# Attention scores for two maps issued together, causal mask moved from the TensorEngine to a fused VectorE add-and-max, and MLA heads processed in pairs

A Trainium2 kernel in Tile, reviewed for correctness before it was run.

## The reference

~~~python
import math
import jax, jax.numpy as jnp
from jax import lax
import numpy as np
D_MODEL = 2048
BATCH = 1
SEQ = 256
DEPTH = 1
MIX_WIDTH = D_MODEL
MLA_V = 128
MLA_HEADS = (MIX_WIDTH // 2) // MLA_V
MLA_NOPE = 128
MLA_ROPE = 64
MLA_QK = MLA_NOPE + MLA_ROPE
Q_LORA = D_MODEL // 4
KV_LORA = D_MODEL // 4
DIFF_V = 128
DIFF_HEADS = (MIX_WIDTH - MLA_HEADS * MLA_V) // DIFF_V
DIFF_QK = 64
DIFF_ROT = DIFF_QK // 4
ROPE_THETA = 500000.0
D_FF = -(-8 * D_MODEL // (3 * 256)) * 256
Q_BLOCK = 128
EPS = 1e-6
IN_SPLITS = (Q_LORA, KV_LORA, MLA_ROPE,
             DIFF_HEADS * 2 * DIFF_QK, DIFF_HEADS * 2 * DIFF_QK, DIFF_HEADS * DIFF_V)
IN_COLS = sum(IN_SPLITS)
kernel_name = "hybrid_mla_diffattn_parallel_heads"
def rmsnorm(x, g):
    xf = x.astype(jnp.float32)
    y = xf * lax.rsqrt(jnp.mean(xf * xf, axis=-1, keepdims=True) + EPS)
    return (y * g.astype(jnp.float32)).astype(x.dtype)
def rope(x, pos):
    r = x.shape[-1]
    half = r // 2
    freqs = 1.0 / (ROPE_THETA ** (jnp.arange(0, r, 2, dtype=jnp.float32) / r))
    ang = pos.astype(jnp.float32)[:, None] * freqs[None, :]
    extra = x.ndim - 3
    ang = ang.reshape((1, ang.shape[0]) + (1,) * extra + (half,))
    cos, sin = jnp.cos(ang), jnp.sin(ang)
    xf = x.astype(jnp.float32)
    x1, x2 = xf[..., :half], xf[..., half:]
    out = jnp.concatenate([x1 * cos - x2 * sin, x2 * cos + x1 * sin], axis=-1)
    return out.astype(x.dtype)
def causal_mask(i, seq):
    qpos = i * Q_BLOCK + jnp.arange(Q_BLOCK)
    return jnp.arange(seq)[None, :] <= qpos[:, None]
def mla_attend(q, k, v):
    B, H, S, D = q.shape
    nb = S // Q_BLOCK
    scale = 1.0 / math.sqrt(D)
    qb = q.reshape(B, H, nb, Q_BLOCK, D).transpose(2, 0, 1, 3, 4)
    def one_block(args):
        qi, i = args
        s = jnp.einsum('bhqd,bhkd->bhqk', qi, k).astype(jnp.float32) * scale
        s = jnp.where(causal_mask(i, S)[None, None], s, -jnp.inf)
        p = jax.nn.softmax(s, axis=-1)
        return jnp.einsum('bhqk,bhkd->bhqd', p.astype(v.dtype), v)
    out = lax.map(one_block, (qb, jnp.arange(nb)))
    return out.transpose(1, 0, 3, 2, 4).reshape(B, S, H, v.shape[-1])
def diff_attend(q, k, v, lam):
    B, H, _, S, D = q.shape
    nb = S // Q_BLOCK
    scale = 1.0 / math.sqrt(D)
    qb = q.reshape(B, H, 2, nb, Q_BLOCK, D).transpose(3, 0, 1, 2, 4, 5)
    def one_block(args):
        qi, i = args
        s = jnp.einsum('bhcqd,bhckd->bhcqk', qi, k).astype(jnp.float32) * scale
        s = jnp.where(causal_mask(i, S)[None, None, None], s, -jnp.inf)
        p = jax.nn.softmax(s, axis=-1)
        a = p[:, :, 0] - lam * p[:, :, 1]
        return jnp.einsum('bhqk,bhkd->bhqd', a.astype(v.dtype), v)
    out = lax.map(one_block, (qb, jnp.arange(nb)))
    return out.transpose(1, 0, 3, 2, 4).reshape(B, S, H, v.shape[-1])
def setup_inputs(seed: int = 0) -> dict:
    key = jax.random.key(seed)
    ks = jax.random.split(key, 24)
    f = jnp.float32
    def nrm(k, shape, fan_in):
        return jax.random.normal(k, shape, f) * (fan_in ** -0.5)
    def gain(k, n):
        return 1.0 + 0.02 * jax.random.normal(k, (DEPTH, n), f)
    return {
        "x": jax.random.normal(ks[0], (BATCH, SEQ, D_MODEL), f),
        "attn_norm": gain(ks[1], D_MODEL),
        "w_in": nrm(ks[2], (DEPTH, D_MODEL, IN_COLS), D_MODEL),
        "q_latent_norm": gain(ks[3], Q_LORA),
        "w_q_up": nrm(ks[4], (DEPTH, Q_LORA, MLA_HEADS * MLA_QK), Q_LORA),
        "kv_latent_norm": gain(ks[5], KV_LORA),
        "w_kv_up": nrm(ks[6], (DEPTH, KV_LORA, MLA_HEADS * (MLA_NOPE + MLA_V)), KV_LORA),
        "mla_q_norm": gain(ks[7], MLA_QK),
        "mla_k_norm": gain(ks[8], MLA_QK),
        "mla_out_norm": gain(ks[9], MLA_V),
        "diff_q_norm": gain(ks[10], DIFF_QK),
        "diff_k_norm": gain(ks[11], DIFF_QK),
        "lambda_q1": 0.1 * jax.random.normal(ks[12], (DEPTH, DIFF_QK), f),
        "lambda_k1": 0.1 * jax.random.normal(ks[13], (DEPTH, DIFF_QK), f),
        "lambda_q2": 0.1 * jax.random.normal(ks[14], (DEPTH, DIFF_QK), f),
        "lambda_k2": 0.1 * jax.random.normal(ks[15], (DEPTH, DIFF_QK), f),
        "diff_out_norm": gain(ks[16], DIFF_V),
        "w_o": nrm(ks[17], (DEPTH, MIX_WIDTH, D_MODEL), MIX_WIDTH),
        "ffn_norm": gain(ks[18], D_MODEL),
        "w_gate": nrm(ks[19], (DEPTH, D_MODEL, D_FF), D_MODEL),
        "w_up": nrm(ks[20], (DEPTH, D_MODEL, D_FF), D_MODEL),
        "w_down": nrm(ks[21], (DEPTH, D_FF, D_MODEL), D_FF),
    }
def reference(x, attn_norm, w_in, q_latent_norm, w_q_up, kv_latent_norm, w_kv_up,
              mla_q_norm, mla_k_norm, mla_out_norm, diff_q_norm, diff_k_norm,
              lambda_q1, lambda_k1, lambda_q2, lambda_k2, diff_out_norm, w_o,
              ffn_norm, w_gate, w_up, w_down):
    B, S, _ = x.shape
    pos = jnp.arange(S, dtype=jnp.int32)
    offs = list(np.cumsum(IN_SPLITS)[:-1])
    for l in range(DEPTH):
        lambda_init = 0.8 - 0.6 * math.exp(-0.3 * l)
        h = rmsnorm(x, attn_norm[l])
        proj = h @ w_in[l]
        c_q, c_kv, k_pe, dq, dk, dv = jnp.split(proj, offs, axis=-1)
        q = (rmsnorm(c_q, q_latent_norm[l]) @ w_q_up[l]).reshape(B, S, MLA_HEADS, MLA_QK)
        kv = (rmsnorm(c_kv, kv_latent_norm[l]) @ w_kv_up[l]).reshape(
            B, S, MLA_HEADS, MLA_NOPE + MLA_V)
        k_nope, v_mla = kv[..., :MLA_NOPE], kv[..., MLA_NOPE:]
        k_pe = jnp.broadcast_to(k_pe[:, :, None, :], (B, S, MLA_HEADS, MLA_ROPE))
        k = jnp.concatenate([k_nope, k_pe], axis=-1)
        q = rmsnorm(q, mla_q_norm[l])
        k = rmsnorm(k, mla_k_norm[l])
        q = jnp.concatenate([q[..., :MLA_NOPE], rope(q[..., MLA_NOPE:], pos)], axis=-1)
        k = jnp.concatenate([k[..., :MLA_NOPE], rope(k[..., MLA_NOPE:], pos)], axis=-1)
        o_mla = mla_attend(q.transpose(0, 2, 1, 3), k.transpose(0, 2, 1, 3),
                           v_mla.transpose(0, 2, 1, 3))
        o_mla = rmsnorm(o_mla, mla_out_norm[l]).reshape(B, S, MLA_HEADS * MLA_V)
        dq = rmsnorm(dq.reshape(B, S, DIFF_HEADS, 2, DIFF_QK), diff_q_norm[l])
        dk = rmsnorm(dk.reshape(B, S, DIFF_HEADS, 2, DIFF_QK), diff_k_norm[l])
        dq = jnp.concatenate([rope(dq[..., :DIFF_ROT], pos), dq[..., DIFF_ROT:]], axis=-1)
        dk = jnp.concatenate([rope(dk[..., :DIFF_ROT], pos), dk[..., DIFF_ROT:]], axis=-1)
        lam = (jnp.exp(jnp.sum(lambda_q1[l].astype(jnp.float32) * lambda_k1[l].astype(jnp.float32)))
               - jnp.exp(jnp.sum(lambda_q2[l].astype(jnp.float32) * lambda_k2[l].astype(jnp.float32)))
               + lambda_init)
        dv = dv.reshape(B, S, DIFF_HEADS, DIFF_V).transpose(0, 2, 1, 3)
        o_diff = diff_attend(dq.transpose(0, 2, 3, 1, 4), dk.transpose(0, 2, 3, 1, 4), dv, lam)
        o_diff = (rmsnorm(o_diff, diff_out_norm[l]) * (1.0 - lambda_init)).astype(x.dtype)
        o_diff = o_diff.reshape(B, S, DIFF_HEADS * DIFF_V)
        x = x + jnp.concatenate([o_mla, o_diff], axis=-1) @ w_o[l]
        h = rmsnorm(x, ffn_norm[l])
        x = x + (jax.nn.silu(h @ w_gate[l]) * (h @ w_up[l])) @ w_down[l]
    return x
_drawn_inputs = setup_inputs
def setup_inputs(seed=0):
    import zlib
    import numpy as np
    out = dict(_drawn_inputs(seed))
    spreads = {}
    factors = {'q_latent_norm': 5.683,
     'kv_latent_norm': 3.675,
     'mla_q_norm': 5.163,
     'mla_k_norm': 5.074,
     'mla_out_norm': 4.485,
     'diff_q_norm': 5.651,
     'diff_k_norm': 6.211,
     'lambda_q2': 8.0,
     'diff_out_norm': 6.033,
     'ffn_norm': 4.86}
    for name, (base, spread) in spreads.items():
        noise = np.random.default_rng([zlib.crc32(name.encode()), seed]).standard_normal(out[name].shape)
        drawn = base * np.exp(spread * noise) if base else spread * noise
        out[name] = __import__('jax').numpy.asarray(drawn.astype(out[name].dtype))
    for name, factor in factors.items():
        out[name] = (out[name] * factor).astype(out[name].dtype)
    return out
~~~

## The kernel before

This version passed the check below.

~~~python
import math
from contextlib import ExitStack
import numpy as np
import concourse.bass as bass
import concourse.tile as tile
from concourse import mybir
F32 = mybir.dt.float32
F32R = mybir.dt.float32r
BF16 = mybir.dt.bfloat16
AF = mybir.ActivationFunctionType
ALU = mybir.AluOpType
AX = mybir.AxisListType
P = 128
S = 256
NT = S // P
D = 2048
DFF = 5632
H = 8
NOPE, ROPE, QK = 128, 64, 192
LORA = 512
DQK, DROT = 64, 16
THETA = 500000.0
EPS = 1e-6
LAMBDA_INIT = 0.8 - 0.6 * math.exp(-0.3 * 0)
NEG = -1e38
FFN_COLS = [1024, 1024, 1024, 1024, 1024, 512]
FFN_PARTS = [[0, 1], [2, 3], [4, 5]]
GROUPS = {"ckv": (D, 576), "cq": (D, 512), "dq": (D, 1024), "dk": (D, 1024), "dv": (D, 1024)}
GROUPS |= {"kup": (LORA, 1024), "vup": (LORA, 1024), "qn": (LORA, 1024), "qr": (LORA, 512)}
GROUPS |= {"o0": (D, 1024), "o1": (D, 1024)}
for _g, _c in enumerate(FFN_COLS):
    GROUPS[f"gate{_g}"] = (D, _c)
    GROUPS[f"up{_g}"] = (D, _c)
for _p, _gs in enumerate(FFN_PARTS):
    for _n in range(2):
        GROUPS[f"down{_p}{_n}"] = (sum(FFN_COLS[g] for g in _gs), 1024)
def blocks_of(cols):
    n = -(-cols // 512)
    return [(i * (cols // n), cols // n) for i in range(n)]
GC = {}
_at = 0
for _name, _n in [
    ("ffn", 16), ("qlat", 4), ("kvlat", 4), ("mq", 1), ("mk", 1), ("mout", 1), ("dout", 1),
    ("dq", 1), ("dk", 1), ("mqr", 64), ("mkr", 64), ("dqr", 16), ("dkr", 16),
    ("lq1", 64), ("lk1", 64), ("lq2", 64), ("lk2", 64),
]:
    GC[_name] = (_at, _at + _n)
    _at += _n
NG = _at
CC = {}
_at = 0
for _name, _n in [("id", 128), ("mask", 128), ("cm", 128), ("sm", 128), ("cd", 32), ("sd", 32), ("m16", 1), ("n16", 1)]:
    CC[_name] = (_at, _at + _n)
    _at += _n
NCST = _at
def body(ctx, tc, a):
    nc = tc.nc
    act, dve, pool, pe = nc.scalar, nc.vector, nc.gpsimd, nc.tensor
    const = ctx.enter_context(tc.tile_pool(name="const", bufs=1))
    wraw = ctx.enter_context(tc.tile_pool(name="wraw", bufs=3))
    wsp = ctx.enter_context(tc.tile_pool(name="wsp", bufs=4))
    outer = ctx.enter_context(tc.tile_pool(name="outer", bufs=1))
    small = ctx.enter_context(tc.tile_pool(name="small", bufs=4))
    ps = ctx.enter_context(tc.tile_pool(name="ps", bufs=1, space=bass.MemoryType.PSUM))
    G = const.tile([P, NG], F32, name="G")
    cst = const.tile([P, NCST], F32, name="cst")
    def g(name, i=None):
        lo, hi = GC[name]
        return G[:, lo:hi] if i is None else G[:, lo + i : lo + i + 1]
    def c(name):
        lo, hi = CC[name]
        return cst[:, lo:hi]
    ident = c("id")
    rot = [0]
    def acc_tile(wide):
        tag, n = "acc", 4
        if wide:
            if rot[0] % 6 >= 4:
                tag, n = "sc", 2
            rot[0] += 1
        return ps.tile([P, 512], F32, name="acc", tag=tag, bufs=n)
    def tr_tile():
        return ps.tile([P, 512], F32, name="tr", tag="tr", bufs=2)
    def sc_tile():
        return ps.tile([P, 512], F32, name="sc", tag="sc", bufs=2)
    def stream(name, lhs, evac, bg=(), wide=False, pre=None, by=None, defer=False, last=False):
        k, cols = GROUPS[name]
        blocks = blocks_of(cols)
        src = a["w_" + name].rearrange("(t p) f -> t p f", p=P)
        nkc = k // P
        acc = [[acc_tile(wide) for _ in blocks] for _ in range(NT)]
        bg = list(bg)
        slots = NT * (by or nkc)
        done = [0]
        def chunk(parts, tts, blks):
            for tt in tts:
                for kc, hi, lo in parts:
                    xh, xl = lhs(kc, tt)
                    for b0, bn in blks:
                        o = acc[tt][b0 // bn][:, :bn]
                        pe.matmul(o, lhsT=xh, rhs=hi[:, b0 : b0 + bn], start=kc == 0, stop=False)
                        pe.matmul(o, lhsT=xh, rhs=lo[:, b0 : b0 + bn], start=False, stop=False)
                    for b0, bn in blks:
                        o = acc[tt][b0 // bn][:, :bn]
                        pe.matmul(o, lhsT=xl, rhs=hi[:, b0 : b0 + bn], start=False, stop=kc == nkc - 1)
                    upto = len(bg) * min(NT * kc + tt + 1, slots) // slots
                    while done[0] < upto:
                        bg[done[0]]()
                        done[0] += 1
        for t in range(nkc // 2):
            if pre:
                pre(t)
            raw = wraw.tile([P, 2, 1024], F32, name="raw")
            parts = [slice(0, 1), slice(1, 2)] if pre and t == 0 else [slice(0, 2)]
            for j in parts:
                nc.sync.dma_start(out=raw[:, j, :cols], in_=src[t].rearrange("p (j f) -> p j f", j=2)[:, j])
            parts = []
            for j in range(2):
                hi = wsp.tile([P, 1024], F32R, name="whi")
                lo = wsp.tile([P, 1024], F32R, name="wlo")
                act.copy(out=hi[:, :cols], in_=raw[:, j, :cols])
                dve.tensor_tensor(
                    out=lo[:, :cols], in0=raw[:, j, :cols], in1=hi[:, :cols].bitcast(F32), op=ALU.subtract
                )
                parts.append((2 * t + j, hi, lo))
                if not (last and t == nkc // 2 - 1):
                    chunk(parts, range(NT), blocks)
                    parts = []
            for tt in range(NT if parts else 0):
                for b in range(len(blocks)):
                    chunk(parts, [tt], [blocks[b]])
                    evac(tt, b, *blocks[b], acc[tt][b][:, : blocks[b][1]])
        if last:
            return None
        def finish():
            for tt in range(NT):
                for b, (b0, bn) in enumerate(blocks):
                    evac(tt, b, b0, bn, acc[tt][b][:, :bn])
        if defer:
            return finish
        finish()
    def rstd_of(ss, n, r):
        shape = list(r.shape)
        dve.tensor_scalar(out=ss, in0=ss, scalar1=1.0 / n, scalar2=EPS, op0=ALU.mult, op1=ALU.add)
        e = neghalf
        for d in shape[1:-1]:
            e = e.unsqueeze(1)
        pool.tensor_tensor(out=r, in0=ss, in1=e.to_broadcast(shape), op=ALU.pow)
        return r
    def rstd_tile(name, shape):
        return small.tile(shape, F32, name=name, tag=name, bufs=1)
    def nop():
        pass
    flip = [0]
    def copy(out, in_, scale=None):
        flip[0] ^= 1
        if flip[0]:
            act.activation(out=out, in_=in_, func=AF.Copy, scale=1.0 if scale is None else scale)
        elif scale is None:
            dve.tensor_copy(out=out, in_=in_)
        else:
            dve.tensor_scalar(out=out, in0=in_, scalar1=scale, scalar2=None, op0=ALU.mult)
    def split(hi, lo, in_, gain):
        act.activation(out=hi, in_=in_, func=AF.Copy, scale=gain)
        dve.scalar_tensor_tensor(
            out=lo, in0=in_, scalar=gain, in1=hi.bitcast(F32), op0=ALU.mult, op1=ALU.subtract
        )
    neghalf = const.tile([P, 1], F32, name="neghalf")
    pool.memset(neghalf, -0.5)
    warm = const.tile([P, 1], F32, name="warm")
    act.activation(out=warm, in_=neghalf, func=AF.Exp)
    zeros = wsp.tile([P, 512], BF16, name="zeros", tag="wlo")
    dve.memset(zeros, 0.0)
    idle = tr_tile()
    for _ in range(10):
        pe.matmul(idle, lhsT=zeros[:, :P], rhs=zeros, start=True, stop=True)
    A = ExitStack()
    att = A.enter_context(tc.tile_pool(name="att", bufs=1))
    def nat8(name):
        return att.tile([P, NT, 1024], F32, name=name, tag="nat8", bufs=3)
    def nat4(name):
        return att.tile([P, NT, 512], F32, name=name, tag="nat4", bufs=2)
    def squares():
        return att.tile([P, 512], F32, name="sq", tag="sq", bufs=2)
    xth = [outer.tile([P, 8, S], F32R, name=f"xth{i}", tag=f"xth{i}") for i in range(2)]
    xtl = [outer.tile([P, 8, S], F32R, name=f"xtl{i}", tag=f"xtl{i}") for i in range(2)]
    x01 = att.tile([P, 16 + 512], F32, name="x01", tag="nat8", bufs=3)
    def x_piece(t):
        r = x01 if t == 0 else att.tile([P, 2 * S], F32, name="xraw", tag="nat4", bufs=2)
        if t == 0:
            nc.sync.dma_start(out=x01, in_=a["xT"][:, : 16 + 512])
        else:
            nc.scalar.dma_start(out=r, in_=a["xT"][:, 16 + t * 512 : 16 + (t + 1) * 512])
        if t == 2:
            nc.scalar.dma_start(out=G, in_=a["G"])
        r = r[:, -2 * S :].rearrange("p (c s) -> p c s", s=S)
        for j in range(2):
            kc = 2 * t + j
            split(xth[kc // 8][:, kc % 8], xtl[kc // 8][:, kc % 8], r[:, j], x01[:, kc : kc + 1])
    def x_lhs(kc, tt):
        sl = slice(tt * P, (tt + 1) * P)
        return xth[kc // 8][:, kc % 8, sl], xtl[kc // 8][:, kc % 8, sl]
    x_v = a["x"].rearrange("(t p) d -> p t d", p=P)
    rx = small.tile([P, NT], F32, name="rx", bufs=1)
    ssx4 = small.tile([P, NT, 2], F32, name="ssx4", bufs=1)
    def x_stat(q):
        def f():
            xn = nat8("xn")
            nc.scalar.dma_start(out=xn, in_=x_v[:, :, q * 1024 : (q + 1) * 1024])
            for tt in range(NT):
                junk = att.tile([P, 1024], BF16, name="junk", tag="sq", bufs=2)
                act.activation(out=junk, in_=xn[:, tt], func=AF.Square, accum_out=ssx4[:, tt, q : q + 1])
        return f
    def x_rstd():
        ssx = small.tile([P, NT], F32, name="ssx", bufs=1)
        dve.tensor_reduce(out=ssx, in_=ssx4, axis=AX.X, op=ALU.add)
        rstd_of(ssx, D, rx)
    ident_bf = const.tile([P, P], BF16, name="ident_bf")
    mask_bf = const.tile([P, P], BF16, name="mask_bf")
    gqk = const.tile([P, 1], F32, name="gqk")
    gd = const.tile([P, 1], F32, name="gd")
    dout = const.tile([P, 1], F32, name="dout")
    neglam = const.tile([P, 1], F32, name="neglam")
    tabs = {}
    def make_constants():
        nc.scalar.dma_start(out=cst, in_=a["cst"])
        dve.tensor_copy(out=ident_bf, in_=c("id"))
        dve.tensor_copy(out=mask_bf, in_=c("mask"))
        dve.tensor_tensor(out=gqk, in0=g("mq"), in1=g("mk"), op=ALU.mult)
        dve.tensor_tensor(out=gd, in0=g("dq"), in1=g("dk"), op=ALU.mult)
        dve.tensor_scalar(out=gd, in0=gd, scalar1=c("m16"), scalar2=c("n16"), op0=ALU.mult, op1=ALU.add)
        dve.tensor_scalar(
            out=dout, in0=g("dout"), scalar1=1.0 - LAMBDA_INIT, scalar2=None, op0=ALU.mult
        )
        lp = small.tile([P, 2, 64], F32, name="lp", bufs=1)
        dve.tensor_tensor(out=lp[:, 0], in0=g("lq1"), in1=g("lk1"), op=ALU.mult)
        dve.tensor_tensor(out=lp[:, 1], in0=g("lq2"), in1=g("lk2"), op=ALU.mult)
        ls = small.tile([P, 2], F32, name="ls", bufs=1)
        dve.tensor_reduce(out=ls, in_=lp, axis=AX.X, op=ALU.add)
        le = small.tile([P, 2], F32, name="le", bufs=1)
        act.activation(out=le, in_=ls, func=AF.Exp)
        dve.tensor_tensor(out=neglam, in0=le[:, 1:2], in1=le[:, 0:1], op=ALU.subtract)
        dve.tensor_scalar(out=neglam, in0=neglam, scalar1=-LAMBDA_INIT, scalar2=None, op0=ALU.add)
    def make_tables(*names):
        def f():
            for name in names:
                make_table(name)
        def make_table(name):
            gain, r = name + "r", ROPE if name[0] == "m" else DROT
            cn, sn = "c" + name[0], "s" + name[0]
            h = r // 2
            C = const.tile([P, NT, r], F32, name="C" + name)
            T = const.tile([P, NT, r], F32, name="T" + name)
            cv, sv = (c(n).rearrange("p (t r) -> p t r", r=r) for n in (cn, sn))
            gg = g(gain).unsqueeze(1)
            dve.tensor_tensor(out=C, in0=cv, in1=gg.to_broadcast([P, NT, r]), op=ALU.mult)
            dve.tensor_tensor(
                out=T[:, :, :h], in0=sv[:, :, :h], in1=gg[:, :, h:].to_broadcast([P, NT, h]), op=ALU.mult
            )
            dve.tensor_tensor(
                out=T[:, :, h:], in0=sv[:, :, h:], in1=gg[:, :, :h].to_broadcast([P, NT, h]), op=ALU.mult
            )
            tabs[name] = (C, T)
        return f
    def rope(x, name, tt, n, r):
        C, T = tabs[name]
        h = r // 2
        t1, t2 = (squares()[:, : n * r].rearrange("p (n r) -> p n r", r=r) for _ in range(2))
        dve.tensor_tensor(out=t1, in0=x, in1=C[:, tt].unsqueeze(1).to_broadcast([P, n, r]), op=ALU.mult)
        dve.tensor_tensor(
            out=t2[:, :, :h], in0=x[:, :, h:], in1=T[:, tt, :h].unsqueeze(1).to_broadcast([P, n, h]), op=ALU.mult
        )
        dve.tensor_tensor(
            out=t2[:, :, h:], in0=x[:, :, :h], in1=T[:, tt, h:].unsqueeze(1).to_broadcast([P, n, h]), op=ALU.mult
        )
        dve.tensor_tensor(out=x, in0=t1, in1=t2, op=ALU.add)
    def sumsq(out, x, n):
        w = x.shape[-1]
        parts = -(-w // 512)
        w, n = w // parts, n // parts
        for i in range(parts):
            sq = squares()
            act.activation(out=sq[:, :w], in_=x[:, i * w : (i + 1) * w], func=AF.Square)
            dve.tensor_reduce(
                out=out[:, i * n : (i + 1) * n],
                in_=sq[:, :w].rearrange("p (n d) -> p n d", n=n),
                axis=AX.X,
                op=ALU.add,
            )
    ckvn = nat8("ckvn")
    cqn = nat4("cqn")
    def evac_scaled(dst, r):
        def f(tt, b, b0, bn, acc):
            copy(dst[:, tt, b0 : b0 + bn], acc, r[:, tt : tt + 1])
        return f
    lat = {}
    def latent(name, x, gain):
        ss = small.tile([P, NT], F32, name="ss" + name, bufs=1)
        T = outer.tile([P, 2, 4, S], F32R, name="T" + name, tag="T" + name)
        def stat():
            for tt in range(NT):
                sq = squares()
                act.activation(out=sq[:, :LORA], in_=x[:, tt, :LORA], func=AF.Square, accum_out=ss[:, tt : tt + 1])
            lat[name] = (T, rstd_of(ss, LORA, rstd_tile("r" + name, [P, NT])))
        def tr(i):
            def f():
                t = tr_tile().rearrange("p (j s) -> p j s", j=2)
                for j in range(2):
                    for tt in range(NT):
                        cc = 2 * i + j
                        pe.transpose(
                            out=t[:, j, tt * P : (tt + 1) * P], in_=x[:, tt, cc * P : (cc + 1) * P], identity=ident
                        )
                for j in range(2):
                    cc = 2 * i + j
                    split(T[:, 0, cc], T[:, 1, cc], t[:, j], g(gain, cc))
            return f
        return [stat, tr(0), tr(1)]
    def lat_lhs(name):
        def f(kc, tt):
            T = lat[name][0]
            sl = slice(tt * P, (tt + 1) * P)
            return T[:, 0, kc, sl], T[:, 1, kc, sl]
        return f
    kr = att.tile([P, NT, ROPE], F32, name="kr")
    sskp = small.tile([P, NT], F32, name="sskp", bufs=1)
    def kpe():
        for tt in range(NT):
            sq = squares()
            act.activation(
                out=sq[:, :ROPE], in_=ckvn[:, tt, LORA : LORA + ROPE], func=AF.Square, accum_out=sskp[:, tt : tt + 1]
            )
            dve.tensor_copy(out=kr[:, tt], in_=ckvn[:, tt, LORA : LORA + ROPE])
            rope(kr[:, tt : tt + 1], "mk", tt, 1, ROPE)
    evac_ckv = stream("ckv", x_lhs, evac_scaled(ckvn, rx), pre=x_piece, wide=True, defer=True)
    stream("cq", x_lhs, evac_scaled(cqn, rx), wide=True, bg=[x_stat(0), x_stat(1), make_constants, x_rstd, evac_ckv, *latent("ckv", ckvn, "kvlat"), make_tables("mk"), kpe])
    kn, vn = nat8("kn"), att.tile([P, NT, 1024], F32, name="vn")
    qn, qr = nat8("qn"), nat4("qr")
    k8 = nat4("k8")
    qTn = att.tile([P, H, S], F32, name="qTn")
    qTr = att.tile([P, H // 2, S], F32, name="qTr")
    kTn = att.tile([P, H, S], F32, name="kTn")
    kTr = att.tile([P, H // 2, S], F32, name="kTr")
    def late(f):
        return lambda *z: f()(*z)
    def heads_T(dst, x, gain, i):
        def f():
            t = tr_tile().rearrange("p (j s) -> p j s", j=2)
            for j in range(2):
                for tt in range(NT):
                    hh = 2 * i + j
                    pe.transpose(
                        out=t[:, j, tt * P : (tt + 1) * P], in_=x[:, tt, hh * P : (hh + 1) * P], identity=ident
                    )
            copy(dst[:, 2 * i : 2 * i + 2], t, gain)
        return f
    def k_prep():
        rk = {}
        def stat(tt):
            def f():
                ss = small.tile([P, H], F32, name="ssk")
                sumsq(ss, kn[:, tt], H)
                dve.tensor_scalar(out=ss, in0=ss, scalar1=sskp[:, tt : tt + 1], scalar2=None, op0=ALU.add)
                rk[tt] = rstd_of(ss, QK, rstd_tile(f"rk{tt}", [P, H]))
            return f
        def scale(tt):
            def f():
                r = rk[tt]
                v = kn[:, tt].rearrange("p (h d) -> p h d", h=H)
                dve.tensor_tensor(out=v, in0=v, in1=r.unsqueeze(2).to_broadcast([P, H, NOPE]), op=ALU.mult)
                dve.tensor_tensor(
                    out=k8[:, tt].rearrange("p (h d) -> p h d", h=H),
                    in0=kr[:, tt].unsqueeze(1).to_broadcast([P, H, ROPE]),
                    in1=r.unsqueeze(2).to_broadcast([P, H, ROPE]),
                    op=ALU.mult,
                )
            return f
        return [
            stat(0), stat(1), scale(0), scale(1), *[heads_T(kTn, kn, None, i) for i in range(4)],
            *[heads_T(kTr, k8, None, i) for i in range(2)],
        ]
    sq_mla = [None, None]
    ssq = [None, None]
    def q_prep():
        def stat0(tt):
            def f():
                ssq[tt] = small.tile([P, H], F32, name=f"ssq{tt}", bufs=1)
                sumsq(ssq[tt], qn[:, tt], H)
            return f
        def stat(tt):
            def f():
                ss = ssq[tt]
                s2 = small.tile([P, H], F32, name="ssq2")
                sumsq(s2, qr[:, tt], H)
                dve.tensor_tensor(out=ss, in0=ss, in1=s2, op=ALU.add)
                sq_mla[tt] = rstd_of(ss, QK, rstd_tile(f"rq{tt}", [P, H]))
            return f
        def turn(tt):
            def f():
                r = sq_mla[tt]
                dve.tensor_scalar(out=r, in0=r, scalar1=QK**-0.5, scalar2=None, op0=ALU.mult)
                rope(qr[:, tt].rearrange("p (h d) -> p h d", h=H), "mq", tt, H, ROPE)
            return f
        return [
            stat0(0), stat0(1), stat(0), stat(1), turn(0), turn(1), *[heads_T(qTn, qn, gqk, i) for i in range(4)],
            *[heads_T(qTr, qr, None, i) for i in range(2)],
        ]
    kp, qp = k_prep(), q_prep()
    stream("kup", lat_lhs("ckv"), late(lambda: evac_scaled(kn, lat["ckv"][1])), wide=True, bg=latent("cq", cqn, "qlat"))
    stream("vup", lat_lhs("ckv"), late(lambda: evac_scaled(vn, lat["ckv"][1])), wide=True, bg=[nop, kp[0], kp[1], nop])
    stream("qn", lat_lhs("cq"), late(lambda: evac_scaled(qn, lat["cq"][1])), wide=True, bg=[kp[2], make_tables("mq", "dq", "dk"), kp[3], nop, *kp[4:8]])
    stream("qr", lat_lhs("cq"), late(lambda: evac_scaled(qr, lat["cq"][1])), wide=True, bg=[*qp[:2], *kp[8:]])
    oth = {}
    otl = {}
    sums = {n: att.tile([P, NT, H], F32, name="sums" + n) for n in ("m", "d")}
    onat = {}
    def scores(t, mms):
        for qb in range(NT):
            n = P * (qb + 1)
            o = t[:, P * qb : P * qb + n]
            last = o[:, n - P :]
            for i, (qt, kt) in enumerate(mms):
                pe.matmul(o, lhsT=qt[:, qb * P : (qb + 1) * P], rhs=kt[:, :n], start=i == 0, stop=False)
            pe.matmul(last, lhsT=ident_bf, rhs=mask_bf, start=False, stop=True)
    def softmax(t, scale, out, total):
        m = small.tile([P, NT], F32, name="m", bufs=6)
        for qb in range(NT):
            dve.tensor_reduce(
                out=m[:, qb : qb + 1], in_=t[:, P * qb : P * (2 * qb + 1)], axis=AX.X, op=ALU.max
            )
        b = small.tile([P, NT], F32, name="b", bufs=6)
        for qb in range(NT):
            dve.tensor_scalar(
                out=b[:, qb : qb + 1], in0=m[:, qb : qb + 1], scalar1=scale[qb], scalar2=-1.0, op0=ALU.mult, op1=ALU.mult
            )
        for qb in range(NT):
            sl = slice(P * qb, P * (2 * qb + 1))
            act.activation(
                out=out[:, sl], in_=t[:, sl], func=AF.Exp, bias=b[:, qb : qb + 1], scale=scale[qb], accum_out=total[qb]
            )
    def transposed(p, dst):
        t = tr_tile()
        for i in range(3):
            pe.transpose(out=t[:, i * P : (i + 1) * P], in_=p[:, i * P : (i + 1) * P], identity=ident)
        copy(dst, t[:, : 3 * P])
    def attend(pT, v, h, dst):
        o = tr_tile()
        vh = slice(h * P, (h + 1) * P)
        pe.matmul(o[:, :P], lhsT=pT[:, :P], rhs=v[:, 0, vh], start=True, stop=True)
        pe.matmul(o[:, P : 2 * P], lhsT=pT[:, P : 2 * P], rhs=v[:, 0, vh], start=True, stop=False)
        pe.matmul(o[:, P : 2 * P], lhsT=pT[:, 2 * P : 3 * P], rhs=v[:, 1, vh], start=False, stop=True)
        copy(dst[:, :, vh], o[:, : 2 * P].rearrange("p (t d) -> p t d", t=NT))
    def probs():
        return att.tile([P, 3 * P], F32, name="p", tag="p", bufs=4)
    def mla_head(h):
        st = {}
        def first():
            t = sc_tile()
            pb = 64 * (h % 2)
            scores(
                t,
                [
                    (qTn[:, h], kTn[:, h]),
                    (qTr[pb : pb + 64, h // 2], kTr[pb : pb + 64, h // 2]),
                ],
            )
            p = st["p"] = probs()
            softmax(t, [sq_mla[tt][:, h : h + 1] for tt in range(NT)], p, [sums["m"][:, tt, h : h + 1] for tt in range(NT)])
        def second():
            st["pT"] = att.tile([P, 3 * P], F32, name="pT", tag="pT", bufs=2)
            transposed(st["p"], st["pT"])
        def third():
            attend(st["pT"], vn, h, onat["m"])
        return first, second, third
    def skewed(heads):
        n = len(heads[0])
        return [
            heads[i - k][k] for i in range(len(heads) + n - 1) for k in range(n) if 0 <= i - k < len(heads)
        ]
    def o_prep(n, gain, tags):
        fac = {}
        def stat(i):
            def f():
                hs = slice(4 * i, 4 * i + 4)
                ss = small.tile([P, NT, 4], F32, name="sso")
                for tt in range(NT):
                    sumsq(ss[:, tt], onat[n][:, tt, 512 * i : 512 * i + 512], 4)
                r = small.tile([P, NT, 4], F32, name="ro")
                dve.reciprocal(out=r, in_=sums[n][:, :, hs])
                dve.tensor_tensor(out=ss, in0=ss, in1=r, op=ALU.mult)
                dve.tensor_tensor(out=ss, in0=ss, in1=r, op=ALU.mult)
                fac[i] = rstd_of(ss, P, rstd_tile(f"fo{n}{i}", [P, NT, 4])), r
            return f
        def scale(i):
            def f():
                f2, r = fac[i]
                dve.tensor_tensor(out=f2, in0=f2, in1=r, op=ALU.mult)
                for tt in range(NT):
                    v = onat[n][:, tt, 512 * i : 512 * i + 512].rearrange("p (h d) -> p h d", h=4)
                    dve.tensor_tensor(
                        out=v, in0=v, in1=f2[:, tt].unsqueeze(2).to_broadcast([P, 4, P]), op=ALU.mult
                    )
            return f
        def tr(i):
            def f():
                if i == 0:
                    oth[n] = outer.tile([P, H, S], F32R, name="oth" + n, tag=tags[0])
                    otl[n] = outer.tile([P, H, S], F32R, name="otl" + n, tag=tags[1])
                t = tr_tile().rearrange("p (j s) -> p j s", j=2)
                for j in range(2):
                    for tt in range(NT):
                        hh = 2 * i + j
                        pe.transpose(
                            out=t[:, j, tt * P : (tt + 1) * P],
                            in_=onat[n][:, tt, hh * P : (hh + 1) * P],
                            identity=ident,
                        )
                split(oth[n][:, 2 * i : 2 * i + 2], otl[n][:, 2 * i : 2 * i + 2], t, gain)
            return f
        return [stat(0), scale(0), tr(0), tr(1), stat(1), scale(1), tr(2), tr(3)]
    dqT = att.tile([P, H, S], F32, name="dqT")
    dkT = att.tile([P, H, S], F32, name="dkT")
    sq_diff = [None, None]
    def diff_prep(name, x, dst):
        is_q = name == "dq"
        rd = {}
        def stat(tt):
            def f():
                ss = small.tile([P, 2 * H], F32, name="ssd")
                sumsq(ss, x[:, tt], 2 * H)
                rd[tt] = rstd_of(ss, DQK, rstd_tile(f"r{name}{tt}", [P, 2 * H]))
            return f
        def turn(tt):
            def f():
                r = rd[tt]
                v = x[:, tt].rearrange("p (n d) -> p n d", d=DQK)
                if is_q:
                    dve.tensor_scalar(out=r, in0=r, scalar1=DQK**-0.5, scalar2=None, op0=ALU.mult)
                    sq_diff[tt] = r
                else:
                    dve.tensor_tensor(out=v, in0=v, in1=r.unsqueeze(2).to_broadcast([P, 2 * H, DQK]), op=ALU.mult)
                rope(v[:, :, :DROT], name, tt, 2 * H, DROT)
            return f
        return [stat(0), stat(1), turn(0), turn(1), *[heads_T(dst, x, gd if is_q else None, i) for i in range(4)]]
    dqn = nat8("dqn")
    onat["m"] = nat8("onm")
    mla = skewed([mla_head(h) for h in range(H)])
    stream("dq", x_lhs, evac_scaled(dqn, rx), bg=[*qp[2:4], qp[6], qp[7], qp[4], qp[5], *qp[8:], *mla[:16]])
    dkn = nat8("dkn")
    dqp, om = diff_prep("dq", dqn, dqT), o_prep("m", g("mout"), ("Tckv", "Tcq"))
    bg = [*dqp[:2], *mla[16:18], *dqp[2:4], *mla[18:], om[0], om[4], *dqp[4:6], om[1], om[5], *dqp[6:]]
    bg += [om[2], om[3], nop, nop]
    stream("dk", x_lhs, evac_scaled(dkn, rx), bg=bg)
    dpT = [att.tile([P, 4, 3 * P], F32, name=f"dpT{i}", tag=("qTn", "kTn")[i]) for i in range(2)]
    s1 = att.tile([P, NT, H], F32, name="s1")
    def diff_head(h):
        st = {}
        def first(m):
            def f():
                t = sc_tile()
                sl = slice(64 * m, 64 * m + 64)
                scores(t, [(dqT[sl, h], dkT[sl, h])])
                p = probs()
                tot = sums["d"] if m == 0 else s1
                i = 2 * h + m
                softmax(t, [sq_diff[tt][:, i : i + 1] for tt in range(NT)], p, [tot[:, tt, h : h + 1] for tt in range(NT)])
                st[m] = p
            return f
        def second():
            p0, p1 = st[0], st[1]
            r1 = small.tile([P, NT], F32, name="r1", bufs=6)
            dve.reciprocal(out=r1, in_=s1[:, :, h])
            dve.scalar_tensor_tensor(
                out=r1, in0=r1, scalar=neglam, in1=sums["d"][:, :, h], op0=ALU.mult, op1=ALU.mult
            )
            for qb in range(NT):
                sl = slice(P * qb, P * (2 * qb + 1))
                dve.scalar_tensor_tensor(
                    out=p0[:, sl], in0=p1[:, sl], scalar=r1[:, qb : qb + 1], in1=p0[:, sl], op0=ALU.mult, op1=ALU.add
                )
        def third():
            transposed(st[0], dpT[h // 4][:, h % 4])
        def both():
            first(0)()
            first(1)()
        return both, second, third
    dvn = outer.tile([P, NT, 1024], F32, name="dvn", tag="xtl1")
    diff = skewed([diff_head(h) for h in range(H)])
    dkp = diff_prep("dk", dkn, dkT)
    stream("dv", x_lhs, evac_scaled(dvn, rx), bg=[*dkp[:2], nop, nop, nop, dkp[2], nop, nop, dkp[3], om[6], om[7], nop, nop, nop, nop, nop, nop, *dkp[4:], *diff])
    onat["d"] = nat8("ond")
    def diff_av(h):
        return lambda: attend(dpT[h // 4][:, h % 4], dvn, h, onat["d"])
    def o_lhs(kc, tt):
        n = "m" if kc < H else "d"
        sl = slice(tt * P, (tt + 1) * P)
        return oth[n][:, kc % H, sl], otl[n][:, kc % H, sl]
    ss2 = small.tile([P, NT, 4], F32, name="ss2", bufs=1)
    ffn = {}
    def open_ffn():
        A.close()
        F = ffn["F"] = ctx.enter_context(tc.tile_pool(name="F", bufs=1))
        x2 = ffn["x2"] = F.tile([P, NT, D], F32, name="x2")
        nc.scalar.dma_start(out=x2, in_=x_v)
    def o_evac(n):
        def f(tt, b, b0, bn, acc):
            F, x2 = ffn["F"], ffn["x2"]
            sl = slice(n * 1024 + b0, n * 1024 + b0 + bn)
            dve.tensor_tensor(out=x2[:, tt, sl], in0=acc, in1=x2[:, tt, sl], op=ALU.add)
            junk = F.tile([P, 512], F32, name="junk")
            act.activation(out=junk, in_=x2[:, tt, sl], func=AF.Square, accum_out=ss2[:, tt, 2 * n + b : 2 * n + b + 1])
        return f
    od = o_prep("d", dout, ("xth0", "xtl0"))
    def h_prep(n):
        def tr(i):
            def f():
                t = tr_tile().rearrange("p (j s) -> p j s", j=2)
                for j in range(2):
                    for tt in range(NT):
                        kc = 8 * n + 2 * i + j
                        pe.transpose(
                            out=t[:, j, tt * P : (tt + 1) * P], in_=x2[:, tt, kc * P : (kc + 1) * P], identity=ident
                        )
                for j in range(2):
                    kc = 2 * i + j
                    split(hth[n][:, kc], htl[n][:, kc], t[:, j], g("ffn", 8 * n + kc))
            return f
        return [tr(i) for i in range(4)]
    av = [diff_av(h) for h in range(H)]
    bg = [*av[:4], od[0], *av[4:6], od[1], *av[6:], od[4], od[2], od[3], od[5], nop, od[6], od[7]]
    stream("o0", o_lhs, o_evac(0), bg=[*bg, open_ffn], by=8)
    F, x2 = ffn["F"], ffn["x2"]
    hth = [F.tile([P, 8, S], F32R, name="hth0"), outer.tile([P, 8, S], F32R, name="hth1", tag="xth1")]
    htl = [F.tile([P, 8, S], F32R, name="htl0"), outer.tile([P, 8, S], F32R, name="htl1", tag="xtl1")]
    stream("o1", o_lhs, o_evac(1), bg=h_prep(0), wide=True)
    ssf = small.tile([P, NT], F32, name="ssf", bufs=1)
    dve.tensor_reduce(out=ssf, in_=ss2, axis=AX.X, op=ALU.add)
    rf = rstd_of(ssf, D, rstd_tile("rf", [P, NT]))
    for f in h_prep(1):
        f()
    def h_lhs(kc, tt):
        sl = slice(tt * P, (tt + 1) * P)
        return hth[kc // 8][:, kc % 8, sl], htl[kc // 8][:, kc % 8, sl]
    out_v = a["out"].rearrange("(t p) d -> p t d", p=P)
    for part, gs in enumerate(FFN_PARTS):
        fh = F.tile([P, 16, S], F32R, name="fh")
        fl = F.tile([P, 16, S], F32R, name="fl")
        at = 0
        bg = []
        for gi in gs:
            held = {}
            def gate_evac(tt, b, b0, bn, acc):
                t = held[tt, b] = F.tile([P, 512], F32, name="sg", bufs=6)
                act.activation(out=t, in_=acc, func=AF.Silu, scale=rf[:, tt : tt + 1])
            def up_evac(tt, b, b0, bn, acc):
                t = held[tt, b]
                dve.scalar_tensor_tensor(
                    out=t, in0=acc, scalar=rf[:, tt : tt + 1], in1=t, op0=ALU.mult, op1=ALU.mult
                )
            def ff_T(tt, b, t, c0):
                def f():
                    p = tr_tile()
                    for j in range(4):
                        pe.transpose(out=p[:, j * P : (j + 1) * P], in_=t[:, j * P : (j + 1) * P], identity=ident)
                    pv = p.rearrange("p (j s) -> p j s", j=4)
                    sl = slice(tt * P, (tt + 1) * P)
                    act.copy(out=fh[:, c0 : c0 + 4, sl], in_=pv)
                    dve.tensor_tensor(
                        out=fl[:, c0 : c0 + 4, sl], in0=pv, in1=fh[:, c0 : c0 + 4, sl].bitcast(F32), op=ALU.subtract
                    )
                return f
            stream(f"gate{gi}", h_lhs, gate_evac, bg=bg, wide=True)
            stream(f"up{gi}", h_lhs, up_evac, wide=True)
            bg = [
                ff_T(tt, b, held[tt, b], at // P + 4 * b)
                for b in range(FFN_COLS[gi] // 512)
                for tt in range(NT)
            ]
            at += FFN_COLS[gi]
        def f_lhs(kc, tt):
            sl = slice(tt * P, (tt + 1) * P)
            return fh[:, kc, sl], fl[:, kc, sl]
        for f in bg:
            f()
        for n in range(2):
            def down_evac(tt, b, b0, bn, acc):
                sl = slice(n * 1024 + b0, n * 1024 + b0 + bn)
                dve.tensor_tensor(out=x2[:, tt, sl], in0=acc, in1=x2[:, tt, sl], op=ALU.add)
                if part == len(FFN_PARTS) - 1:
                    nc.sync.dma_start(out=out_v[:, tt, sl], in_=x2[:, tt, sl])
            stream(f"down{part}{n}", f_lhs, down_evac, wide=True, last=part == len(FFN_PARTS) - 1 and n == 1)
def _tables():
    pos = np.arange(S, dtype=np.float32)
    cst = np.zeros((P, NCST), np.float32)
    def put(name, v):
        cst[:, CC[name][0] : CC[name][1]] = v
    put("id", np.eye(P, dtype=np.float32))
    put("mask", np.where(np.arange(P)[None, :] <= np.arange(P)[:, None], 0.0, NEG))
    for cn, sn, r in (("cm", "sm", ROPE), ("cd", "sd", DROT)):
        freqs = np.float32(1.0) / np.power(np.float32(THETA), np.arange(0, r, 2, dtype=np.float32) / np.float32(r))
        ang = (pos[:, None] * freqs[None, :].astype(np.float32)).astype(np.float32)
        cos, sin = np.cos(ang), np.sin(ang)
        both = lambda u, v: np.concatenate([u, v], 1).reshape(NT, P, r).transpose(1, 0, 2).reshape(P, NT * r)
        put(cn, both(cos, cos))
        put(sn, both(-sin, sin))
    rot = (np.arange(P) % DQK < DROT)[:, None]
    put("m16", np.where(rot, 0.0, 1.0))
    put("n16", np.where(rot, 1.0, 0.0))
    return cst
def _packed(w, cols):
    w = w[:, cols]
    k, n = w.shape
    return np.ascontiguousarray(w.reshape(k // 256, 2, P, n).transpose(0, 2, 1, 3)).reshape(k // 2, 2 * n)
def _laid_out(i):
    x = np.asarray(i["x"])[0]
    arrays = {"x": np.ascontiguousarray(x)}
    xT = x.T.reshape(16, P, S).transpose(1, 0, 2).reshape(P, 16 * S)
    arrays["xT"] = np.concatenate([np.asarray(i["attn_norm"])[0].reshape(16, P).T, xT], 1)
    G = np.zeros((P, NG), np.float32)
    def put(name, v):
        G[:, GC[name][0] : GC[name][1]] = v
    vec = {n: np.asarray(i[k])[0] for n, k in (
        ("attn", "attn_norm"), ("ffn", "ffn_norm"), ("qlat", "q_latent_norm"), ("kvlat", "kv_latent_norm"),
        ("mq", "mla_q_norm"), ("mk", "mla_k_norm"), ("mout", "mla_out_norm"), ("dout", "diff_out_norm"),
        ("dq", "diff_q_norm"), ("dk", "diff_k_norm"),
        ("lq1", "lambda_q1"), ("lk1", "lambda_k1"), ("lq2", "lambda_q2"), ("lk2", "lambda_k2"),
    )}
    for n in ("ffn", "qlat", "kvlat", "mout", "dout"):
        put(n, vec[n].reshape(-1, P).T)
    for n in ("mq", "mk"):
        put(n, vec[n][:NOPE, None])
        put(n + "r", vec[n][None, NOPE:])
    for n in ("dq", "dk"):
        put(n, np.concatenate([vec[n], vec[n]])[:, None])
        put(n + "r", vec[n][None, :DROT])
    for n in ("lq1", "lk1", "lq2", "lk2"):
        put(n, vec[n][None, :])
    arrays["G"] = G
    arrays["cst"] = _tables()
    w = np.asarray(i["w_in"])[0]
    arrays["w_ckv"] = _packed(w, slice(LORA, 2 * LORA + ROPE))
    arrays["w_cq"] = _packed(w, slice(0, LORA))
    at = 2 * LORA + ROPE
    for n in ("dq", "dk", "dv"):
        arrays["w_" + n] = _packed(w, slice(at, at + 1024))
        at += 1024
    w = np.asarray(i["w_q_up"])[0].reshape(LORA, H, QK)
    arrays["w_qn"] = _packed(w[:, :, :NOPE].reshape(LORA, -1), slice(None))
    arrays["w_qr"] = _packed(w[:, :, NOPE:].reshape(LORA, -1), slice(None))
    w = np.asarray(i["w_kv_up"])[0].reshape(LORA, H, NOPE + P)
    arrays["w_kup"] = _packed(w[:, :, :NOPE].reshape(LORA, -1), slice(None))
    arrays["w_vup"] = _packed(w[:, :, NOPE:].reshape(LORA, -1), slice(None))
    w = np.asarray(i["w_o"])[0]
    for n in range(2):
        arrays[f"w_o{n}"] = _packed(w, slice(n * 1024, (n + 1) * 1024))
    at = 0
    wg, wu = np.asarray(i["w_gate"])[0], np.asarray(i["w_up"])[0]
    for gi, cols in enumerate(FFN_COLS):
        arrays[f"w_gate{gi}"] = _packed(wg, slice(at, at + cols))
        arrays[f"w_up{gi}"] = _packed(wu, slice(at, at + cols))
        at += cols
    w = np.asarray(i["w_down"])[0]
    at = 0
    for p, gs in enumerate(FFN_PARTS):
        rows = sum(FFN_COLS[gi] for gi in gs)
        for n in range(2):
            arrays[f"w_down{p}{n}"] = _packed(w[at : at + rows], slice(n * 1024, (n + 1) * 1024))
        at += rows
    return arrays
def kernel(**inputs):
    import concourse.bacc as _bacc
    from concourse.bass_utils import run_bass_kernel_spmd as _run
    arrays = _laid_out(inputs)
    nc = _bacc.Bacc("TRN2", target_bir_lowering=False, num_devices=1)
    aps = {
        n: nc.dram_tensor(f"in_{n}", v.shape, mybir.dt.from_np(v.dtype), kind="ExternalInput").ap()
        for n, v in arrays.items()
    }
    aps["out"] = nc.dram_tensor("out_0", (S, D), F32, kind="ExternalOutput").ap()
    with tile.TileContext(nc) as tc:
        with ExitStack() as ctx:
            body(ctx, tc, aps)
    r = _run(nc, [{f"in_{n}": v for n, v in arrays.items()}], core_ids=[0])
    return r.results[0]["out_0"].reshape(1, S, D)
~~~

## The change

The change takes the causal mask off the TensorEngine: the identity-times-mask matmul goes, and one `tensor_tensor_reduce` adds the mask, finds the row maximum and moves the scores from PSUM to SBUF, where `Exp` then runs in place. Score matmuls for two maps are interleaved so that the 64-row RoPE and differential matmuls, which sit on opposite halves of the array, come next to each other. MLA heads therefore become pairs, `mla_pair(g2)`, with the same three skewed stages, and the background lists are re-cut for twelve stages instead of twenty-four.

~~~diff
--- before.py
+++ after.py
@@ -214,19 +214,18 @@
     def x_rstd():
         ssx = small.tile([P, NT], F32, name="ssx", bufs=1)
         dve.tensor_reduce(out=ssx, in_=ssx4, axis=AX.X, op=ALU.add)
         rstd_of(ssx, D, rx)
-    ident_bf = const.tile([P, P], BF16, name="ident_bf")
-    mask_bf = const.tile([P, P], BF16, name="mask_bf")
+    mask = const.tile([P, 2 * P], BF16, name="mask")
     gqk = const.tile([P, 1], F32, name="gqk")
     gd = const.tile([P, 1], F32, name="gd")
     dout = const.tile([P, 1], F32, name="dout")
     neglam = const.tile([P, 1], F32, name="neglam")
     tabs = {}
     def make_constants():
         nc.scalar.dma_start(out=cst, in_=a["cst"])
-        dve.tensor_copy(out=ident_bf, in_=c("id"))
-        dve.tensor_copy(out=mask_bf, in_=c("mask"))
+        pool.memset(mask[:, :P], 0.0)
+        dve.tensor_copy(out=mask[:, P:], in_=c("mask"))
         dve.tensor_tensor(out=gqk, in0=g("mq"), in1=g("mk"), op=ALU.mult)
         dve.tensor_tensor(out=gd, in0=g("dq"), in1=g("dk"), op=ALU.mult)
         dve.tensor_scalar(out=gd, in0=gd, scalar1=c("m16"), scalar2=c("n16"), op0=ALU.mult, op1=ALU.add)
         dve.tensor_scalar(
@@ -413,21 +412,38 @@
     oth = {}
     otl = {}
     sums = {n: att.tile([P, NT, H], F32, name="sums" + n) for n in ("m", "d")}
     onat = {}
-    def scores(t, mms):
-        for qb in range(NT):
-            n = P * (qb + 1)
-            o = t[:, P * qb : P * qb + n]
-            last = o[:, n - P :]
-            for i, (qt, kt) in enumerate(mms):
-                pe.matmul(o, lhsT=qt[:, qb * P : (qb + 1) * P], rhs=kt[:, :n], start=i == 0, stop=False)
-            pe.matmul(last, lhsT=ident_bf, rhs=mask_bf, start=False, stop=True)
+    def scores(maps):
+        n = len(maps[0][1])
+        if n == 2:
+            order = [(m, 0, qb) for m in range(2) for qb in (1, 0)] + [(m, 1, qb) for qb in (1, 0) for m in range(2)]
+        else:
+            order = [(m, 0, qb) for qb in (1, 0) for m in range(2)]
+        for m, i, qb in order:
+            t, mms = maps[m]
+            qt, kt = mms[i]
+            pe.matmul(
+                t[:, P * qb : P * (2 * qb + 1)],
+                lhsT=qt[:, qb * P : (qb + 1) * P],
+                rhs=kt[:, : P * (qb + 1)],
+                start=i == 0 and qb == 1,
+                stop=i == n - 1,
+                skip_group_check=True,
+            )
     def softmax(t, scale, out, total):
         m = small.tile([P, NT], F32, name="m", bufs=6)
         for qb in range(NT):
-            dve.tensor_reduce(
-                out=m[:, qb : qb + 1], in_=t[:, P * qb : P * (2 * qb + 1)], axis=AX.X, op=ALU.max
+            sl = slice(P * qb, P * (2 * qb + 1))
+            dve.tensor_tensor_reduce(
+                out=out[:, sl],
+                in0=t[:, sl],
+                in1=mask[:, P * (1 - qb) :],
+                op0=ALU.add,
+                op1=ALU.max,
+                scale=1.0,
+                scalar=-3e38,
+                accum_out=m[:, qb : qb + 1],
             )
         b = small.tile([P, NT], F32, name="b", bufs=6)
         for qb in range(NT):
             dve.tensor_scalar(
@@ -435,9 +451,9 @@
             )
         for qb in range(NT):
             sl = slice(P * qb, P * (2 * qb + 1))
             act.activation(
-                out=out[:, sl], in_=t[:, sl], func=AF.Exp, bias=b[:, qb : qb + 1], scale=scale[qb], accum_out=total[qb]
+                out=out[:, sl], in_=out[:, sl], func=AF.Exp, bias=b[:, qb : qb + 1], scale=scale[qb], accum_out=total[qb]
             )
     def transposed(p, dst):
         t = tr_tile()
         for i in range(3):
@@ -451,27 +467,36 @@
         pe.matmul(o[:, P : 2 * P], lhsT=pT[:, 2 * P : 3 * P], rhs=v[:, 1, vh], start=False, stop=True)
         copy(dst[:, :, vh], o[:, : 2 * P].rearrange("p (t d) -> p t d", t=NT))
     def probs():
         return att.tile([P, 3 * P], F32, name="p", tag="p", bufs=4)
-    def mla_head(h):
+    def mla_pair(g2):
+        heads = (2 * g2, 2 * g2 + 1)
         st = {}
         def first():
-            t = sc_tile()
-            pb = 64 * (h % 2)
+            ts = [sc_tile() for _ in heads]
             scores(
-                t,
                 [
-                    (qTn[:, h], kTn[:, h]),
-                    (qTr[pb : pb + 64, h // 2], kTr[pb : pb + 64, h // 2]),
-                ],
-            )
-            p = st["p"] = probs()
-            softmax(t, [sq_mla[tt][:, h : h + 1] for tt in range(NT)], p, [sums["m"][:, tt, h : h + 1] for tt in range(NT)])
+                    (
+                        t,
+                        [
+                            (qTn[:, h], kTn[:, h]),
+                            (qTr[64 * m : 64 * m + 64, g2], kTr[64 * m : 64 * m + 64, g2]),
+                        ],
+                    )
+                    for m, (h, t) in enumerate(zip(heads, ts))
+                ]
+            )
+            for h, t in zip(heads, ts):
+                p = st[h] = probs()
+                softmax(t, [sq_mla[tt][:, h : h + 1] for tt in range(NT)], p, [sums["m"][:, tt, h : h + 1] for tt in range(NT)])
         def second():
-            st["pT"] = att.tile([P, 3 * P], F32, name="pT", tag="pT", bufs=2)
-            transposed(st["p"], st["pT"])
+            for h in heads:
+                pT = att.tile([P, 3 * P], F32, name="pT", tag="pT", bufs=2)
+                transposed(st[h], pT)
+                st[h] = pT
         def third():
-            attend(st["pT"], vn, h, onat["m"])
+            for h in heads:
+                attend(st[h], vn, h, onat["m"])
         return first, second, third
     def skewed(heads):
         n = len(heads[0])
         return [
@@ -543,30 +568,27 @@
             return f
         return [stat(0), stat(1), turn(0), turn(1), *[heads_T(dst, x, gd if is_q else None, i) for i in range(4)]]
     dqn = nat8("dqn")
     onat["m"] = nat8("onm")
-    mla = skewed([mla_head(h) for h in range(H)])
-    stream("dq", x_lhs, evac_scaled(dqn, rx), bg=[*qp[2:4], qp[6], qp[7], qp[4], qp[5], *qp[8:], *mla[:16]])
+    mla = skewed([mla_pair(i) for i in range(H // 2)])
+    stream("dq", x_lhs, evac_scaled(dqn, rx), bg=[*qp[2:4], qp[6], qp[7], qp[4], qp[5], *qp[8:], *mla[:9]])
     dkn = nat8("dkn")
     dqp, om = diff_prep("dq", dqn, dqT), o_prep("m", g("mout"), ("Tckv", "Tcq"))
-    bg = [*dqp[:2], *mla[16:18], *dqp[2:4], *mla[18:], om[0], om[4], *dqp[4:6], om[1], om[5], *dqp[6:]]
+    bg = [*dqp[:2], mla[9], *dqp[2:4], *mla[10:], om[0], om[4], *dqp[4:6], om[1], om[5], *dqp[6:]]
     bg += [om[2], om[3], nop, nop]
     stream("dk", x_lhs, evac_scaled(dkn, rx), bg=bg)
     dpT = [att.tile([P, 4, 3 * P], F32, name=f"dpT{i}", tag=("qTn", "kTn")[i]) for i in range(2)]
     s1 = att.tile([P, NT, H], F32, name="s1")
     def diff_head(h):
         st = {}
-        def first(m):
-            def f():
-                t = sc_tile()
-                sl = slice(64 * m, 64 * m + 64)
-                scores(t, [(dqT[sl, h], dkT[sl, h])])
-                p = probs()
+        def both():
+            ts = [sc_tile() for _ in range(2)]
+            scores([(ts[m], [(dqT[64 * m : 64 * m + 64, h], dkT[64 * m : 64 * m + 64, h])]) for m in range(2)])
+            for m in range(2):
+                p = st[m] = probs()
                 tot = sums["d"] if m == 0 else s1
                 i = 2 * h + m
-                softmax(t, [sq_diff[tt][:, i : i + 1] for tt in range(NT)], p, [tot[:, tt, h : h + 1] for tt in range(NT)])
-                st[m] = p
-            return f
+                softmax(ts[m], [sq_diff[tt][:, i : i + 1] for tt in range(NT)], p, [tot[:, tt, h : h + 1] for tt in range(NT)])
         def second():
             p0, p1 = st[0], st[1]
             r1 = small.tile([P, NT], F32, name="r1", bufs=6)
             dve.reciprocal(out=r1, in_=s1[:, :, h])
@@ -579,11 +601,8 @@
                     out=p0[:, sl], in0=p1[:, sl], scalar=r1[:, qb : qb + 1], in1=p0[:, sl], op0=ALU.mult, op1=ALU.add
                 )
         def third():
             transposed(st[0], dpT[h // 4][:, h % 4])
-        def both():
-            first(0)()
-            first(1)()
         return both, second, third
     dvn = outer.tile([P, NT, 1024], F32, name="dvn", tag="xtl1")
     diff = skewed([diff_head(h) for h in range(H)])
     dkp = diff_prep("dk", dkn, dkT)
~~~

## The check

The check is the build for the chip, then a run in the instruction-level simulator with its race detector on. The run must end, and the outputs must be finite and agree with the reference within bounds. The ways it can end:

A. it passes
B. a data race: two accesses to the same memory (SBUF, PSUM or DRAM) that nothing orders, a PSUM bank conflict among them
C. a semaphore race: a wait that different increments can meet, or an increment or clear that is not ordered with a wait and can change what the wait sees
D. deadlock or hang: instructions wait on each other for ever, whether the build finds the cycle, the simulator stops, or the run times out
E. NaN or inf turns up in an output or on the way
F. wrong values: finite, but they differ from the reference by more than the check allows
G. a read of memory that was never written or still holds another tile's data, or an access out of bounds
H. the build refuses the kernel: no space, an operand or instruction that the hardware rules do not allow, or a check of the builder such as low-precision accumulation
I. the chip stops the program with an error

## The review, before the run

**Slots of `pT` and `tr` (least trust).** `skewed` emits, for each `i`, the stages with `k` ascending. For four pairs the order is first0; first1, second0; first2, second1, third0; first3, second2, third1; and so on. `second` of pair 1 is therefore written before `third` of pair 0.

Before the change, each `second` made one `pT`. With `tag="pT", bufs=2`, second0 and second1 took the two slots. Third0 then freed one before second2 needed it.

Now `second` loops `for h in heads` and makes two `pT` tiles, and `bufs=2` is unchanged. Second0 fills both slots with pT0 and pT1. Their last readers are the `attend` matmuls of third0.

Second1 then runs `transposed` twice:
- Its transposes write tr tiles A and B. The tag `tr` has `bufs=2`, so A and B hold both slots.
- `copy(dst, t[:, : 3 * P])` from A is the first write of pT2. It needs a `pT` slot, so it waits for pT0 or pT1 to be released.
- That release needs the `attend` matmuls of third0, which write `o = tr_tile()`, the third tr tile C.
- C needs the slot of A or B, and each is freed only by its own copy into pT2 or pT3.

The cycle is: copy A waits for pT0, pT0 waits for the matmuls into C, and C waits for copy A. Reordering does not help. Tiles of one tag are first written in code order, so C cannot get ahead of A and B. The transposes into A and B need only `p` tiles, so nothing holds them back. All of these stages lie in `mla[:9]`, inside the `dq` stream. `acc` and `sc` offer no way out, since neither `transposed` nor `attend` uses them.

**`p` slots.** For MLA, first0 and first1 take four. First2 needs the two that second0's transposes release, and second0 comes earlier, so this is safe. For the differential heads, both2 needs one more slot, for example that of p0, which third0 frees later in the code. Third0 needs only `tr` and the standing `dpT`, so it can go ahead. The old version had the same pattern.

**`sc` slots.** Each pair takes exactly two banks. `dq`, `dk` and `dv` are not `wide`, so their accumulators stay in `acc`. The readers of `sc` are now only the `tensor_tensor_reduce` instructions, so the banks free earlier. Safe.

**PSUM written bits.** `start=i == 0 and qb == 1` clears the whole 2 KiB bank on the first matmul into it. The `qb == 0` matmul then finds clear bits at columns 0:128 and overwrites. The Trainium skill's PSUM page lists this idiom for groups on disjoint columns. Both blocks have the same operand producers and share a bank, so their order holds. `skip_group_check=True` covers the interleaved groups.

**Row tiles.** The 64-row matmuls of m=0 and m=1 go to different `sc` tiles, hence different banks, so no bank conflict arises.

**Mask layout.** `mask[:, P * (1 - qb) :]` gives the triangle for qb=0 (128 columns), and zeros followed by the triangle for qb=1 (256 columns). The widths match `sl`. Both halves are written in `make_constants` before any use.

**Numerics.** A masked score is about -1e38, above the seed -3e38. The scale is positive and well below one, so `Exp` sees a large negative finite input and gives 0. In-place `Exp` on `out[:, sl]` follows the max that produces its bias. Safe.

**Operands.** `tensor_tensor_reduce` has one PSUM input, one SBUF input and an SBUF output, all starting at partition 0. The remaining build risk is the builder's acceptance of its arguments.

**Background lists.** `mla[:9]`, `mla[9]` and `mla[10:]` cover all twelve stages, and om[0] still follows the last `third`.

Chances: A 5%, B 1%, C 1%, D 86%, E 1%, F 2%, G 1%, H 3%, I 0%.

Forecast: D

## The result

The version deadlocked.

~~~text
DeadlockException: Deadlock detected!
Tile pT_1499 (needed by I-1504, InstActivation from kernel.py::158) is waiting for a slot of tag 'pT' (without tag= or offset=, a tile's tag is its name) of pool 'att' (bufs=2); all of that tag's slots are held by pT_1425, pT_1431.
Tile tr_1521 (needed by I-1522, InstMatmult from kernel.py::465) is waiting for a slot of tag 'tr' (without tag= or offset=, a tile's tag is its name) of pool 'ps' (bufs=2); all of that tag's slots are held by tr_1500, tr_1506.
Tile acc_1626 (needed by I-1636, InstMatmult from kernel.py::101) is waiting for a slot of tag 'acc' (without tag= or offset=, a tile's tag is its name) of pool 'ps' (bufs=4); all of that tag's slots are held by acc_1111, acc_1112, acc_1113, acc_1114.
Tile whi_1739 (needed by I-1741, InstTensorCopy from kernel.py::121) is waiting for a slot of tag 'whi' (without tag= or offset=, a tile's tag is its name) of pool 'wsp' (bufs=4); all of that tag's slots are held by whi_1632, whi_1658, whi_1686, whi_1714.
Tile raw_1906 (needed by I-1907, InstDMACopy from kernel.py::116) is waiting for a slot of tag 'raw' (without tag= or offset=, a tile's tag is its name) of pool 'wraw' (bufs=3); all of that tag's slots are held by raw_1737, raw_1798, raw_1860.
If the tiles on a line above must be live at the same time, raise bufs= for their tag or give some of them another tag.
  line 799, in kernel: with tile.TileContext(nc) as tc:
~~~

## The repair

A later version passed the same check. Against the failing version:

~~~diff
--- before.py
+++ after.py
@@ -500,7 +500,10 @@
     def skewed(heads):
         n = len(heads[0])
         return [
-            heads[i - k][k] for i in range(len(heads) + n - 1) for k in range(n) if 0 <= i - k < len(heads)
+            heads[i - k][k]
+            for i in range(len(heads) + n - 1)
+            for k in (0, *range(n - 1, 0, -1))
+            if 0 <= i - k < len(heads)
         ]
     def o_prep(n, gain, tags):
         fac = {}
~~~

## Why

**The fault.** `second` in `mla_pair` now makes two `pT` tiles per call (`for h in heads:`), while the tag still has `bufs=2`. `skewed` still emits the stages of each step with `k` ascending, so `second` of one pair is written before `third` of the pair before it. The relevant code order is:

1. `second` of pair 0 makes pT0 and pT1, which fills both `pT` slots.
2. `second` of pair 1 makes pT2 with tr tile A, then pT3 with tr tile B.
3. `third` of pair 0 calls `attend` twice. Each call starts with `o = tr_tile()`; the first is tr tile C.

The transposes into A and B need only probabilities, so they run, and A and B hold both `tr` slots. The rest closes a circle:

- The copy out of A is the first write of pT2, and it waits for pT0 or pT1.
- pT0 and pT1 are read last by the `attend` matmuls in step 3, later in code. The first of those matmuls is also the first write of C.
- C waits for the slot of A or B, and each is freed only by its own copy into pT2 or pT3.

**The message matches.** One pass of the loop in `second` uses six numbers: a `pT` tile, a `tr` tile, three transposes and a copy. The holders pT_1425 and pT_1431 are six apart, so they are one pair. pT_1499, tr_1500, three transposes and I-1504 make the first pass of the next `second`; tr_1506 falls in its second pass. The first `second` fills both slots and the next one cannot proceed, so these are pairs 0 and 1. tr_1521, wanted by the matmul I-1522, is then C.

Before the change each `second` made one `pT`. At `second` of head 1 the two slots held heads 0 and 1, and `third` of head 0 freed one before `second` of head 2 was written.

**The other three lines are consequences.** acc_1111 to acc_1114 are four consecutive tiles, as the `dq` stream allocates. acc_1626 is then wanted by `dk`, whose stalled matmuls hold `whi`, which in turn holds `raw`. A likely reason that `dq` does not evacuate is the `nat8` tag. `dqn` is first written at the end of the `dq` stream, after `onm`, whose first write is the copy in the blocked `attend`. The message does not name `dqn`, so this link is inferred.

**The repair.** The one changed line iterates `for k in (0, *range(n - 1, 0, -1))`, that is 0, 2, 1. Step 2 becomes first of pair 2, third of pair 0, second of pair 1. Now C is written before A and B. `third` of pair 0 depends only on work earlier in code, and it frees pT0 and pT1 before pT2 is needed. Every later step has the same order, so no more than two `pT` tiles need to be live. This is a cure, since the circular wait no longer exists. The lists still cover all twelve stages: `mla[9]` is now a `third` and `mla[10]` a `second`.

The repair also reorders the differential heads, which do not use `pT`; nothing shows that they needed it. The mask, `tensor_tensor_reduce` and `scores` lines are untouched in the passing version and have nothing to do with the fault.

Raising `pT` to `bufs=4` would also break the circle by the same count, but it is not run, and whether the space suffices is not shown. A third `tr` bank is not available: 4 `acc`, 2 `sc` and 2 `tr` already make eight.

## On a chip

The deadlock was raised while building, at `with tile.TileContext(nc) as tc:`, so no program existed to run on a chip. The circle lies in the slot assignment of this code order and not in a simulator rule; this rests on the tool message and the code, and nothing shown runs it on a chip.

## The review in hindsight

The review was right in letter and in cause. The deciding step was to expand `skewed` by hand and see that "`second` of pair 1 is therefore written before `third` of pair 0". It then counted two `pT` tiles per `second` against the unchanged `bufs=2`.

It did not stop at the full `pT` tag, which alone would only have been a wait. It followed the release to the `attend` matmuls, saw that they need a `tr` tile, and showed that both `tr` slots sit with the blocked copies. The first two waiting tiles in the tool message are of exactly these two tags.

It also closed the escape by reordering, through the rule that tiles of one tag are first written in code order. Its findings on the mask, the written bits and the `sc` and `p` slots agree with the repaired version, which keeps those lines, though in a new stage order, and passes. There is no real flaw to name.

## What to carry to other kernels

When a pipeline stage is widened to handle two items, recount every rotating tag it fills against `bufs=`, at the point where the next producer is written ahead of the previous consumer. A full tag becomes a deadlock when the consumer that would free it needs a slot of a second tag, all of whose slots the waiting producers already hold. In a skewed software pipeline, writing the older item's consuming stage before the newer item's producing stage keeps the live count down without more buffers.
